# A change to a kernel

A Trainium2 kernel in raw Bass. Each change is traced through the code before it is run; then its result is given, and at the end why.

## The inputs

From the reference program:

~~~python
D_MODEL = 2048
BATCH = 1
SEQ = 256
DEPTH = 2
CHUNK = 64
N_MIXERS = 2
HEAD_DIM = 64
A_HEADS = D_MODEL // HEAD_DIM
A_KV_HEADS = A_HEADS // 8
A_GROUP = A_HEADS // A_KV_HEADS
A_WINDOW = 128
A_WINDOW_CHUNKS = A_WINDOW // CHUNK
A_BAND = A_WINDOW_CHUNKS * CHUNK
A_Q_DIM = A_HEADS * HEAD_DIM
A_KV_DIM = A_KV_HEADS * HEAD_DIM
A_IN_DIM = A_Q_DIM + 2 * A_KV_DIM
REL_BUCKETS = 32
REL_MAX_DISTANCE = 128
B_HEADS = D_MODEL // HEAD_DIM
B_DIM = B_HEADS * HEAD_DIM
B_IN_DIM = 3 * B_DIM + B_HEADS
B_Q_BLOCK = 128
FFN_HIDDEN = -(-8 * D_MODEL // (3 * 256)) * 256
N_A_LAYERS = (DEPTH + 1) // 2
N_B_LAYERS = DEPTH // 2
RMS_EPS = 1e-6
kernel_name = "hybrid_swa_sink_fox_trunk"
_drawn_inputs = setup_inputs
def setup_inputs(seed: int = 0) -> dict:
    key = jax.random.key(seed)
    keys = jax.random.split(key, 13)
    def nrm(k, shape, scale):
        return jax.random.normal(k, shape, jnp.float32) * scale
    x = nrm(keys[0], (BATCH, SEQ, D_MODEL), 1.0)
    w_qkv_a = nrm(keys[1], (N_A_LAYERS, D_MODEL, A_IN_DIM), D_MODEL ** -0.5)
    b_qkv_a = nrm(keys[2], (N_A_LAYERS, A_IN_DIM), 0.01)
    w_o_a = nrm(keys[3], (N_A_LAYERS, A_Q_DIM, D_MODEL), A_Q_DIM ** -0.5)
    b_o_a = nrm(keys[4], (N_A_LAYERS, D_MODEL), 0.01)
    sinks_a = nrm(keys[5], (N_A_LAYERS, A_HEADS), 0.5)
    rel_bias_table = nrm(keys[6], (REL_BUCKETS, A_HEADS), 0.5)
    w_in_b = nrm(keys[7], (N_B_LAYERS, D_MODEL, B_IN_DIM), D_MODEL ** -0.5)
    b_forget_b = jax.random.uniform(keys[8], (N_B_LAYERS, B_HEADS), jnp.float32, 1.0, 6.0)
    w_o_b = nrm(keys[9], (N_B_LAYERS, B_DIM, D_MODEL), B_DIM ** -0.5)
    w_gate_up = nrm(keys[10], (DEPTH, D_MODEL, 2 * FFN_HIDDEN), D_MODEL ** -0.5)
    w_down = nrm(keys[11], (DEPTH, FFN_HIDDEN, D_MODEL), FFN_HIDDEN ** -0.5)
    norm_gains = 1.0 + nrm(keys[12], (DEPTH, 4, D_MODEL), 0.02)
    return {"x": x, "w_qkv_a": w_qkv_a, "b_qkv_a": b_qkv_a, "w_o_a": w_o_a, "b_o_a": b_o_a,
            "sinks_a": sinks_a, "rel_bias_table": rel_bias_table, "w_in_b": w_in_b,
            "b_forget_b": b_forget_b, "w_o_b": w_o_b, "w_gate_up": w_gate_up,
            "w_down": w_down, "norm_gains": norm_gains}
def setup_inputs(seed=0):
    import zlib
    import numpy as np
    out = dict(_drawn_inputs(seed))
    spreads = {}
    factors = {'sinks_a': 8.0}
    for name, (base, spread) in spreads.items():
        noise = np.random.default_rng([zlib.crc32(name.encode()), seed]).standard_normal(out[name].shape)
        drawn = base * np.exp(spread * noise) if base else spread * noise
        out[name] = __import__('jax').numpy.asarray(drawn.astype(out[name].dtype))
    for name, factor in factors.items():
        out[name] = (out[name] * factor).astype(out[name].dtype)
    return out
~~~

## The kernel

This version passes the check below. Parts that the changes do not touch are left out, as marked.

~~~python
from contextlib import ExitStack
import numpy as np
import concourse.bass as bass
from concourse import mybir
F32 = mybir.dt.float32
F32R = mybir.dt.float32r
BF16 = mybir.dt.bfloat16
I32 = mybir.dt.int32
ALU = mybir.AluOpType
ACT = mybir.ActivationFunctionType
AX = mybir.AxisListType
P = 128
SEQ = 256
TT = SEQ // P
D = 2048
KT = D // P
HD = 64
HEADS = D // HD
GROUPS = 4
GH = HEADS // GROUPS
NC = 512
NB = D // NC
KC = 4
CPB = KT // KC
CHUNK_W = KC * NC
KV = D // 8
HID = 5632
HB = HID // NC
HT = HID // P
RAW = 4
# ... lines 31 to 33 left out
ONE = 1
CHUNK_TOK = 64
BUCKETS = 32
RELW = 3 * CHUNK_TOK
# ... lines 38 to 55 left out
    before = (k - 1) // 2 * (per_down + per_o)
# ... lines 57 to 68 left out
def hybrid_trunk(nc, x, w_qkv_a, b_qkv_a, w_o_a, b_o_a, sinks_a, rel_bias_table, w_in_b,
                 b_forget_b, w_o_b, w_gate_up, w_down, norm_gains, hot, out):
    rel_scratch = nc.dram_tensor("rel_scratch", [HEADS, CHUNK_TOK, RELW], F32, kind="Internal").ap()
    cum_scratch = nc.dram_tensor("cum_scratch", [HEADS, SEQ], F32, kind="Internal").ap()
    with ExitStack() as ctx:
        def sb(name, shape, dt=F32):
            return ctx.enter_context(nc.sbuf_tensor(name, shape, dt))
# ... lines 76 to 78 left out
        h_hi = sb("h_hi", [P, KT, SEQ], F32R)
        h_lo = sb("h_lo", [P, KT, SEQ], F32R)
        raw = sb("raw", [P, RAW, CHUNK_W])
        w_hi = sb("w_hi", [P, 2, CHUNK_W], F32R)
# ... lines 83 to 90 stand in the diff
        rel_sb = room[0:HEADS, 1, P:P + RELW]
        junk = sb("junk", [P, TT, 2, NC], BF16)
        ssq = sb("ssq", [P, TT, NB + 1])
        var = sb("var", [P, TT])
        half_var = sb("half_var", [P, TT])
        newton = sb("newton", [P, TT])
        bits = sb("bits", [P, TT], I32)
        r_post = sb("r_post", [P, TT])
        r_pre = sb("r_pre", [P, TT])
# ... lines 100 to 106 stand in the diff
            def asb(name, shape, dt=F32):
                return own.enter_context(nc.sbuf_tensor(name, shape, dt))
# ... lines 109 to 133 left out
        with ExitStack() as own:
# ... lines 135 to 139 left out
            d_hi = fsb("d_hi", [P, 2, SEQ], F32R)
            d_lo = fsb("d_lo", [P, 2, SEQ], F32R)
        bank = ctx.enter_context(nc.psum_tensor("bank", [P, 8, NC], F32))
# ... lines 143 to 146 left out
        hi_ready = sem("hi_ready")
        lo_ready = sem("lo_ready")
        chunk_used = sem("chunk_used")
        acc_done = sem("acc_done")
        acc_evac = sem("acc_evac")
        down_done = sem("down_done")
        dhi_ready = sem("dhi_ready")
        d_ready = sem("d_ready")
# ... lines 155 to 157 left out
        table_landed = sem("table_landed")
        ident_ready = sem("ident_ready")
        tri_ready = sem("tri_ready")
        gain_done = sem("gain_done")
        gain_ready = sem("gain_ready")
# ... lines 163 to 166 left out
        rel_done = sem("rel_done")
        rel_ready = sem("rel_ready")
        rel_stored = sem("rel_stored")
# ... lines 170 to 180 left out
        h_ready = by_token("h_ready")
# ... lines 182 to 184 left out
        ht_ready = [sem(f"ht_ready{t}") for t in range(TT)]
# ... lines 186 to 209 left out
        block = ctx.enter_context(nc.Block())
        def heads_of(b):
# ... lines 212 to 217 stand in the diff
                   + [(2, 2), (2, 3)] + [(3, c) for c in range(CPB)])
        o_end = {j: max(i for i, (j_, _) in enumerate(o_order) if j_ == j) + 1 for j in range(NB)}
        h_order = ((0, 0), (0, 1), (1, 0), (1, 1), (0, 2), (1, 2), (0, 3), (1, 3))
        def wait_m(eng, k, j, t, n_end):
            if t == 1 and j == NB - 1:
                eng.wait_ge(chunk_used, n_end)
            else:
                eng.wait_ge(m_done[t], m_seen(k, j, t))
        def wait_block(eng, b, n_end, t):
            if t == 0:
                eng.wait_ge(acc_done, b + 1)
            else:
                eng.wait_ge(chunk_used, n_end)
# ... lines 231 to 233 left out
        def _(sp):
            def load(n, src, slot, cols=NC, first=False):
                if not first:
                    sp.wait_ge(lo_ready, n - (RAW - 1))
# ... lines 238 to 282 left out
        def _(pool):
            for s in (*tr_free, *ht_ready, smax_ready, o_ready, pv_done, ht_done):
                pool.sem_inc(s, ONE)
            nc.gpsimd.memset(ident[:], 0.0).then_inc(ident_ready, 1)
            pool.dma_start(sinks[:], sinks_a.to_broadcast([P, HEADS])).then_inc(small_landed, 16)
            pool.dma_start(bfor[:], b_forget_b.to_broadcast([P, HEADS])).then_inc(small_landed, 16)
# ... lines 289 to 292 left out
            nc.gpsimd.memset(ssq[:, :, NB:NB + 1], EPS).then_inc(eps_ready, 1)
# ... lines 294 to 297 left out
            def bias_load(row, c0, b):
                if b is not None:
                    pool.wait_ge(acc_evac, 2 * b + 2)
                src = row[:, bass.ds(c0, NC)]
                pool.dma_start(bias_row[:], src.to_broadcast([P, NC])).then_inc(bias_landed, 16)
            def h_split(k, t, j):
# ... lines 304 to 310 stand in the diff
                    pool.wait_ge(s, v)
                pool.dma_start(gain_bc, norm_gains[layer, which:which + 1, :].to_broadcast([P, D]))\
                    .then_inc(post_landed, 16)
            bias_load(b_qkv_a, D, None)
            pool.wait_ge(rel_ready, 1)
            pool.dma_start(rel_scratch, rel_sb.unsqueeze(1).to_broadcast([HEADS, CHUNK_TOK, RELW]))\
                .then_inc(rel_stored, 16)
            for j in range(NB):
                for t in range(TT):
                    h_split(0, t, j)
            pool.wait_ge(rel_stored, 16)
            for t in range(TT):
                pool.wait_ge(h_ready[t], use_of(0, NB - 1))
            for half, place in enumerate(b_o_rows):
# ... lines 325 to 338 left out
            for g in range(1, GROUPS):
                pool.wait_ge(smax_ready, ONE + 3 * g)
# ... lines 341 to 375 left out
        def _(pe):
            def chunk(n, c, stat_hi, stat_lo, cols=NC, b0=0, evac=None, slots=(), opened=False, marked=True,
                      at=None, h_of=None):
                par = (c if at is None else at) % 2
                slots = list(slots) + [None] * 3
                first, last = c == 0 and not opened, c == CPB - 1
                pe.wait_ge(hi_ready, n + 1)
                def part_of(part, t):
                    for k in range(KC):
                        m = product(par, c, part, k, t, stat_hi, stat_lo, bank[:, b0 + t, 0:cols],
                                    start=first and part == 0 and k == 0,
                                    stop=last and part == 2 and k == KC - 1)
                    return m
                if not last:
                    for part in range(3):
                        if part == 2:
                            pe.wait_ge(lo_ready, n + 1)
                        for t in range(TT):
                            if h_of is not None:
                                wait_h(h_of, c, t, part)
                            if first and part == 0 and evac is not None:
                                pe.wait_ge(acc_evac, evac + t + 1)
                            m = part_of(part, t)
                        if part == 2:
                            m.then_inc(chunk_used, 1)
                        if slots[part]:
                            slots[part]()
                else:
                    for t in range(TT):
                        for part in range(3):
                            if h_of is not None:
                                wait_h(h_of, c, t, part)
# ... lines 408 to 419 stand in the diff
                st = (stat_hi, stat_lo, stat_hi)[part][:, KC * c + k, t * P:(t + 1) * P]
                return nc.tensor.matmul(acc, st, words, start=start, stop=stop)
            def wait_h(k, j, t, part):
                if part < 2:
                    pe.wait_ge((hhi_ready, h_ready)[part][t], use_of(k, j))
            def transposes(src, dst_bank, wait=None, done=None, blocks=4):
                for i in range(blocks):
                    m = nc.tensor.transpose(bank[:, dst_bank, i * P:(i + 1) * P], src[:, i * P:(i + 1) * P],
                                            ident[:])
                m.then_inc(done, 1)
            def x_transposes(k, j, t):
                if k:
# ... lines 432 to 448 stand in the diff
                    wait_h(k, c, t, part)
                    for i in range(KC):
# ... lines 451 to 477 stand in the diff
                    for t in range(TT):
                        x_transposes(k, 3, t)
                chunk(n + 2, 2, h_hi, h_lo, h_of=k, slots=(None, last_transposes))
# ... lines 481 to 483 left out
            def attention_slots(a, layer, g):
                def tr_q():
                    if layer == 0:
                        pe.wait_ge(acc_evac, 2 * (PHASES["a_q"][1] + g) + 2)
                    else:
                        pe.wait_ge(acc_evac, 2 * (PHASES["b_qkv"][1] + 3 * g))
                    for t in range(TT):
                        pe.wait_ge(tr_free[t], ONE + kt_uses(a, 0))
                        transposes(q_nat[:, t, :], TB + t, done=tr_done[t])
                def tr_k():
                    for t in range(TT):
                        pe.wait_ge(tr_free[t], ONE + kt_uses(a, 1))
# ... lines 496 to 502 left out
                def qk(b):
# ... lines 504 to 515 left out
                def tr_p(b):
# ... lines 517 to 521 left out
                def pv(b):
# ... lines 523 to 540 left out
                def tr_o(t):
                    pe.wait_ge(o_ready, ONE + 2 * a + t + 1)
                    pe.wait_ge(tr_free[t], ONE + kt_uses(a, 4 if t == 0 else 5))
                    transposes(o_nat[:, t, :], TB + t, done=tr_done[t])
                def both(*fs):
                    def run():
                        for f, *args in fs:
                            f(*args)
# ... lines 549 to 555 stand in the diff
                    return slots[3 * c:3 * c + 3]
                return slots[3 * c:3 * c + 2]
            def attended_block(n, b, a, layer, g):
                slots = attention_slots(a, layer, g)
# ... lines 560 to 562 left out
            def plain_block(n, b, cols=NC):
                for c in range(CPB):
                    chunk(n + c, c, h_hi, h_lo, cols=cols, evac=2 * (b - 1))
            def out_projection(n, b, layer):
                a = GROUPS * layer + GROUPS - 1
# ... lines 568 to 576 stand in the diff
                        if layer == 0:
# ... lines 578 to 589 stand in the diff
                for t in range(TT):
                    for i, (j, c) in enumerate(o_order[-2:]):
                        for part in range(3):
                            if t == 0 and part == 0:
                                pe.wait_ge(hi_ready, n + i + 1)
                            if t == 0 and part == 2:
                                pe.wait_ge(lo_ready, n + i + 1)
# ... lines 597 to 604 stand in the diff
                        m.then_inc(m_done[0], 1)
            def ffn(n_up, b_up, n_down, k, layer):
                def hidden_transpose(i, t):
                    pe.wait_ge(acc_evac, 2 * (b_up + 2 * i + 1) + t + 1)
                    pe.wait_ge(ht_ready[t], ONE + HB * layer + i)
                    transposes(hid_nat[:, t, :], TB + t, done=ht_done)
                def gate_up(i, first):
# ... lines 612 to 614 left out
                    else:
                        for c in range(CPB):
                            chunk(n + c, c, h_hi, h_lo, evac=2 * (b - 2),
                                  slots=(None, None, lambda: hidden_transpose(i - 1, 0)) if c == 0 else
                                  (lambda: hidden_transpose(i - 1, 1),) if c == 1 else ())
                    for c in range(CPB):
                        chunk(n + CPB + c, c, h_hi, h_lo, b0=2, evac=None if first else 2 * (b - 1))
# ... lines 622 to 631 stand in the diff
                    for part in range(3):
                        if part == 2:
                            pe.wait_ge(lo_ready, n + 1)
# ... lines 635 to 656 stand in the diff
                        steps = [(part, j) for part in range(3) for j in range(NB)]
                        if c == RAW - 1:
                            steps = [(0, j) for j in range(NB)] + [(part, j) for j in range(NB) for part in (1, 2)]
                        for s, (part, j) in enumerate(steps):
                            if t == 0 and s == 0:
                                pe.wait_ge(hi_ready, n + 1)
                                pe.wait_ge(d_ready, HT * layer + RAW * i + c + 1)
                            if t == 0 and part == 2 and j == 0:
                                pe.wait_ge(lo_ready, n + 1)
                            stop = c == RAW - 1 and part == 2
                            m = nc.tensor.matmul(bank[:, 2 * j + t, :],
                                                 (d_hi, d_lo, d_hi)[part][:, c % 2, t * P:(t + 1) * P],
                                                 (w_hi, w_hi, w_lo)[part][:, c % 2, NC * j:NC * (j + 1)],
# ... lines 670 to 685 stand in the diff
            with pe.Fori(1, GROUPS) as g:
                attended_block(n + CPB * g, b + g, g - 1, 0, g - 1)
# ... lines 688 to 709 left out
        def _(act):
            def split(n, c, words=CHUNK_W):
                if not (isinstance(n, int) and n < 2):
                    act.wait_ge(chunk_used, n - 1)
                act.wait_ge(landed[c % RAW], (n - c % RAW) * (16 // RAW) + 16)
                nc.scalar.activation(w_hi[:, c % 2, 0:words], raw[:, c % RAW, 0:words], ACT.Copy)\
                    .then_inc(hi_ready, 1)
# ... lines 717 to 723 stand in the diff
                    act.wait_ge(done, count - 2)
                nc.scalar.activation(junk[:, t, j % 2, :], src, ACT.Square, scale=D ** -0.5,
                                     accum_out=ssq[:, t, j:j + 1]).then_inc(done, 1)
            def x_squares(k, t, j):
                if k:
                    act.wait_ge(x_updated[t], m_use(k, j))
                else:
                    act.wait_ge(x_landed[j], 16)
                squares(xres[:, t, NC * j:NC * (j + 1)], t, j, xsq_done[t], use_of(k, j))
            def m_squares(k, t, j):
                squares(bank[:, 2 * j + t, :], t, j, sq_done[t], m_use(k, j))
            def boundary(n, k, words=None):
# ... lines 736 to 741 left out
                for j in range(first_j, NB):
                    if n < CHUNKS and j == max(first_j, 2):
                        h_round(k, 0, 0)
                    wait_m(act, k, j, 1, n)
# ... lines 746 to 753 stand in the diff
                    h_round(k, 1, j)
                    x_squares(k, 1, j)
                split(n + 2, 2)
                for j in range(2, NB):
# ... lines 758 to 762 left out
            def evac_copy(b, n_end, dst, cols=NC):
                for t in range(TT):
                    wait_block(act, b, n_end, t)
                    nc.scalar.activation(dst[:, t, 0:cols], bank[:, t, 0:cols], ACT.Copy, scale=r_pre[:, t:t + 1])\
                        .then_inc(acc_evac, 1)
            def attention(a, layer, g, evac):
                def out_q():
                    act.wait_ge(tr_done[0], 6 * a + 1)
                    nc.scalar.activation(q_t[:, :, 0:P], bank[:, TB, :].rearrange("p (i q) -> p i q", q=P),
                                         ACT.Copy, scale=HD ** -0.5).then_inc(tr_free[0], 1)
                def out_k():
                    act.wait_ge(tr_done[0], 6 * a + 2)
                    if layer == 0:
                        nc.scalar.activation(k_t[:, 0, 0:P], bank[:, TB, 0:P], ACT.Copy).then_inc(tr_free[0], 1)
                    else:
                        nc.scalar.activation(k_t[:, :, 0:P], bank[:, TB, :].rearrange("p (i q) -> p i q", q=P),
                                             ACT.Copy).then_inc(tr_free[0], 1)
# ... lines 780 to 792 left out
                def out_p(b):
                    act.wait_ge(tr_done[0], 6 * a + 3 + b + (1 if b == 2 else 0))
                    act.wait_ge(pv_done, ONE + 3 * a + b)
                    nc.scalar.activation(probs_t[:, 0, :], bank[:, TB, :], ACT.Copy).then_inc(tr_free[0], 1)
# ... lines 797 to 819 left out
            def ffn(n_up, b_up, n_down, k, layer):
# ... lines 821 to 826 left out
                def out_hidden(i):
                    act.wait_ge(ht_done, ONE + 2 * (HB * layer + i) + 1)
                    nc.scalar.activation(hid_t[:, bass.ds(KC * i, KC), 0:P],
                                         bank[:, TB, :].rearrange("p (i q) -> p i q", q=P), ACT.Copy)\
                        .then_inc(ht_ready[0], 1)
# ... lines 832 to 837 left out
                def d_round(i, c):
                    nc.scalar.activation(d_hi[:, c % 2, :], hid_t[:, bass.ds(RAW * i + c, 1), :], ACT.Copy)\
                        .then_inc(dhi_ready, 1)
# ... lines 841 to 843 left out
                with act.Fori(1, HB) as i:
                    n = n_up + 2 * CPB * i
                    for c in range(CPB):
                        split(n + c + 1, c + 1)
# ... lines 848 to 857 stand in the diff
                        d_round(i, c + 1)
                with act.Fori(0, HT // RAW - 1) as i:
                    for c in range(RAW):
                        down(i, c)
# ... lines 862 to 865 left out
            act.dma_start(hot_sb, hot).then_inc(table_landed, 16)
            act.dma_start(table_sb, rel_bias_table).then_inc(table_landed, 16)
            for t in range(TT):
                h_round(0, t, 0)
            split(0, 0)
            for c in range(CPB):
                split(c + 1, c + 1)
# ... lines 873 to 880 stand in the diff
            with act.Fori(1, GROUPS) as g:
                attended_block(n + CPB * g, g - 1, 0, g - 1)
# ... lines 883 to 915 left out
        def _(dve):
# ... lines 917 to 921 left out
            def split(n, c, words=CHUNK_W):
                dve.wait_ge(hi_ready, n + 1)
                nc.vector.tensor_tensor(w_lo[:, c % 2, 0:words], raw[:, c % RAW, 0:words],
                                        w_hi[:, c % 2, 0:words], ALU.subtract).then_inc(lo_ready, 1)
# ... lines 926 to 943 left out
            def gain_m(k, t, j):
                dve.wait_ge(sq_done[t], m_use(k, j))
                part = bank[:, 2 * j + t, :]
                nc.vector.tensor_tensor(part, part, gain_bc[:, NC * j:NC * (j + 1)], ALU.mult)\
                    .then_inc(gained[t], 1)
            def update_x(k, t, j):
                dve.wait_ge(gained[t], m_use(k, j))
                part = xres[:, t, NC * j:NC * (j + 1)]
                nc.vector.scalar_tensor_tensor(part, bank[:, 2 * j + t, :], r_post[:, t:t + 1], part,
                                               ALU.mult, ALU.add).then_inc(x_updated[t], 1)
# ... lines 954 to 962 stand in the diff
            def root_m(k, t):
                dve.wait_ge(sq_done[t], m_use(k, NB - 1))
                inverse_rms(r_post, (t,))
            def root_x(k):
                for t in range(TT):
                    dve.wait_ge(xsq_done[t], use_of(k, NB - 1))
                inverse_rms(r_pre, range(TT))
                nc.vector.memset(spare[:, 0:1], 0.0).then_inc(r_ready, 1)
            def boundary(n, k, words=None):
                after_down = k % 2 == 0
                if after_down:
                    dve.wait_ge(post_landed, 16 * k)
# ... lines 975 to 1011 stand in the diff
                wait_block(dve, b, n_end, t)
                nc.vector.scalar_tensor_tensor(dst[:, t, :], bank[:, t, :], r_pre[:, t:t + 1], bias_row[:],
                                               ALU.mult, ALU.add).then_inc(acc_evac, 1)
            def attention(a, layer, g, evac):
                def begin():
                    if layer == 0:
                        dup = v_nat[:, :, 0:P].rearrange("p t (u d) -> p t u d", u=2)
                        for u in range(2):
                            last = nc.vector.tensor_copy(dup[:, :, u, :], k_nat[:, :, bass.ds(HD * g, HD)])
                        last.then_inc(kdup_ready, 1)
                        nc.vector.tensor_copy(sink_g[:], sinks[:, bass.ds(GH * g, GH)]).then_inc(sink_ready, 1)
                def out_q():
                    dve.wait_ge(tr_done[1], 6 * a + 1)
                    nc.vector.tensor_scalar(q_t[:, :, P:SEQ], bank[:, TB + 1, :].rearrange("p (i q) -> p i q", q=P),
                                            HD ** -0.5, None, ALU.mult).then_inc(tr_free[1], 1)
                def out_k():
                    dve.wait_ge(tr_done[1], 6 * a + 2)
                    if layer == 0:
                        nc.vector.tensor_copy(k_t[:, 0, P:SEQ], bank[:, TB + 1, 0:P]).then_inc(tr_free[1], 1)
                    else:
                        nc.vector.tensor_copy(k_t[:, :, P:SEQ],
                                              bank[:, TB + 1, :].rearrange("p (i q) -> p i q", q=P))\
                            .then_inc(tr_free[1], 1)
                def bias_scores(b):
# ... lines 1036 to 1067 left out
                def denominators(b):
                    h0, h1 = heads_of(b)
                    dve.wait_ge(exp_done, 3 * a + b + 1)
                    den = rsum[:, b, h0:h1]
                    if layer == 0:
                        nc.vector.tensor_tensor(den, den, sinke[:, b, h0:h1], ALU.add).then_inc(den_ready, 1)
                        dve.wait_ge(den_ready, 3 * g + b + 1)
                    nc.vector.reciprocal(rden[:, min(b, 1), h0:h1], den).then_inc(rden_ready, 1)
                def out_p(b):
                    dve.wait_ge(tr_done[1], 6 * a + 3 + b)
                    dve.wait_ge(pv_done, ONE + 3 * a + b)
                    nc.vector.tensor_copy(probs_t[:, 1, :], bank[:, TB + 1, :]).then_inc(tr_free[1], 1)
                def out_attended(t):
                    dve.wait_ge(pv_done, ONE + 3 * a + (1 if t == 0 else 3))
                    dve.wait_ge(rden_ready, 3 * a + (1 if t == 0 else 3))
                    nc.vector.tensor_tensor(o_nat[:, t, :].rearrange("p (h d) -> p h d", d=HD),
                                            bank[:, O0 + t, :].rearrange("p (h d) -> p h d", d=HD),
                                            rden[:, t, :].unsqueeze(2).to_broadcast([P, GH, HD]), ALU.mult)\
                        .then_inc(o_ready, 1)
                def split_o(t):
                    dve.wait_ge(ahi_ready, 2 * a + t + 1)
                    tiles = bass.ds(4 * g, 4)
                    nc.vector.tensor_tensor(a_lo[:, tiles, t * P:(t + 1) * P],
# ... lines 1091 to 1100 stand in the diff
                for c in range(CPB):
                    split(n + c + 1, c + 1)
                    parts[c]()
            def out_projection(n, layer):
                attended_block(n, GROUPS * layer + GROUPS - 1, layer, GROUPS - 1)
                k = 2 * layer + 1
# ... lines 1107 to 1113 stand in the diff
            def ffn(n_up, b_up, n_down, k, layer):
                def swiglu(i):
                    for t in range(TT):
                        wait_block(dve, b_up + 2 * i + 1, n_up + 2 * CPB * (i + 1), t)
                        dve.wait_ge(acc_evac, 2 * (b_up + 2 * i) + 2)
                        dve.wait_ge(ht_done, ONE + 2 * (HB * layer + i))
                        nc.vector.scalar_tensor_tensor(hid_nat[:, t, :], bank[:, 2 + t, :], r_pre[:, t:t + 1],
                                                       gate[:, t, :], ALU.mult, ALU.mult)\
                            .then_inc(acc_evac, 1)
                def out_hidden(i):
                    dve.wait_ge(ht_done, ONE + 2 * (HB * layer + i) + 2)
                    nc.vector.tensor_copy(hid_t[:, bass.ds(KC * i, KC), P:SEQ],
                                          bank[:, TB + 1, :].rearrange("p (i q) -> p i q", q=P))\
                        .then_inc(ht_ready[1], 1)
                def d_split(i, c):
                    m = HT * layer + RAW * i + c
                    dve.wait_ge(dhi_ready, m + 1)
                    nc.vector.tensor_tensor(d_lo[:, c % 2, :], hid_t[:, bass.ds(RAW * i + c, 1), :],
                                            d_hi[:, c % 2, :], ALU.subtract).then_inc(d_ready, 1)
                def down(i, c, last=False):
                    if not last:
                        d_split(i, c + 1)
                        split(n_down + RAW * i + c + 1, c + 1)
# ... lines 1137 to 1139 left out
                with dve.Fori(1, HB) as i:
                    n = n_up + 2 * CPB * i
                    swiglu(i - 1)
                    for c in range(CPB):
                        split(n + c + 1, c + 1)
                        if c == 1:
# ... lines 1146 to 1177 stand in the diff
            dve.wait_ge(bias_landed, 32)
            for t in range(TT):
                evac_biased(b, n + CPB, q_nat, t)
            dve.wait_ge(small_landed, 32)
            with dve.Fori(1, GROUPS) as g:
                def evac(t):
                    dve.wait_ge(bias_landed, 16 * g + 32)
                    evac_biased(b + g, n + CPB * g + CPB, q_nat, t)
# ... lines 1186 to 1246 left out
~~~

## The check

Each version is built for the chip and then run in the instruction-level simulator with its race detector on. The run must end, and the outputs must be finite and agree with the reference within bounds. A version can fail by a data race, a semaphore race, a deadlock, NaN or inf, wrong values, a read of memory that it has not written, or a refusal by the build. The simulator fills memory that was never written with NaN and refuses most reads of bytes that still belong to an earlier tile.

## Change 1, to the kernel above

~~~diff
--- before.py
+++ after.py
@@ -83,8 +83,8 @@
         w_lo = sb("w_lo", [P, 2, CHUNK_W], F32R)
         ident = sb("ident", [P, P])
         gain_t = sb("gain_t", [P, P])
-        hf = sb("hf", [P, TT, NC])
-        room = sb("room", [P, TT, NC])
+        hf_ring = sb("hf", [P, 2, TT, NC])
+        room = hf_ring[:, 1]
         hot_sb = room[0:BUCKETS, 0, 0:RELW]
         gain_rows = room[:, 0, 2 * P:3 * P]
         table_sb = room[0:BUCKETS, 1, 0:HEADS]
@@ -100,7 +100,7 @@
         tri = sb("tri", [P, SEQ])
         bfor = sb("bfor", [P, HEADS])
         spare = sb("spare", [P, 4])
-        b_o_rows = (hf[0:1, :, :], room[0:1, :, :])
+        b_o_rows = hf_ring[0:1, 0], hf_ring[0:1, 1]
         wide = sb("wide", [P, GH, SEQ])
         gain_bc = wide[:, :, :].rearrange("p h k -> p (h k)")
         with ExitStack() as own:
@@ -212,6 +212,8 @@
             return ((0, GH), (0, GH // 2), (GH // 2, GH))[b]
         def use_of(k, j):
             return NB * k + j + 1
+        def hf_of(k, t, j):
+            return hf_ring[:, j % 2 if k else 0, t, :]
         def m_use(k, j):
             return NB * (k - 1) + j + 1
         o_order = ([(0, 0), (0, 1), (0, 2), (2, 0), (2, 1), (0, 3)] + [(1, c) for c in range(CPB)]
@@ -304,7 +306,7 @@
                 pool.wait_ge(hhi_ready[t], use_of(k, j))
                 nc.gpsimd.tensor_tensor(
                     h_lo[:, KC * j:KC * (j + 1), t * P:(t + 1) * P],
-                    hf[:, t, :].rearrange("p (k q) -> p k q", q=P),
+                    hf_of(k, t, j).rearrange("p (k q) -> p k q", q=P),
                     h_hi[:, KC * j:KC * (j + 1), t * P:(t + 1) * P], ALU.subtract).then_inc(h_ready[t], 1)
             def post_gain(layer, which, waits):
                 for s, v in waits:
@@ -408,12 +410,12 @@
                             if t == 0 and part == 2:
                                 pe.wait_ge(lo_ready, n + 1)
                             m = part_of(part, t)
+                            if part == 0 and slots[t]:
+                                slots[t]()
                         if t == TT - 1:
                             m.then_inc(chunk_used, 1)
                         elif marked:
                             m.then_inc(acc_done, 1)
-                        if slots[t]:
-                            slots[t]()
             def product(par, c, part, k, t, stat_hi, stat_lo, acc, start, stop, cols=None):
                 cols = acc.shape[-1]
                 words = (w_hi, w_hi, w_lo)[part][:, par, k * cols:(k + 1) * cols]
@@ -432,17 +434,22 @@
                     pe.wait_ge(x_updated[t], m_use(k, j))
                 elif t == 0:
                     pe.wait_ge(x_landed[j], 16)
-                    if j == 1:
+                    if j == 3:
                         pe.wait_ge(rel_ready, 1)
                 transposes(xres[:, t, NC * j:NC * (j + 1)], 2 * j + t, done=bt_done[t])
             def start_block():
                 def both_transposes(j):
                     for t in range(TT):
                         x_transposes(0, j, t)
+                def relative_bias():
+                    pe.wait_ge(table_landed, 32)
+                    nc.tensor.matmul(bank[0:HEADS, 7, 0:RELW], table_sb, hot_sb, start=True, stop=True)\
+                        .then_inc(rel_done, 1)
                 both_transposes(0)
                 for c in range(CPB):
                     chunk(c, c, h_hi, h_lo, h_of=0,
-                          slots=((lambda: both_transposes(c + 1)),) if c < CPB - 1 else ())
+                          slots=((lambda: both_transposes(c + 1)) if c < CPB - 1 else None,
+                                 relative_bias if c == 0 else None))
             def first_block(n, k):
                 def part_of(c, t, part):
                     pe.wait_ge((hi_ready, hi_ready, lo_ready)[part], n + c + 1)
@@ -451,27 +458,20 @@
                         m = product(c % 2, c, part, i, t, h_hi, h_lo, bank[:, t, :],
                                     start=c == 0 and part == 0 and i == 0, stop=False)
                     return m
-                after_down = k % 2 == 0
-                x_transposes(k, 1, 0)
-                for c in range(2):
-                    for part in range(2):
-                        part_of(c, 0, part)
-                if not after_down:
-                    x_transposes(k, 0, 1)
+                part_of(0, 0, 0)
+                part_of(0, 0, 1)
+                part_of(1, 0, 0)
+                x_transposes(k, 0, 1)
+                part_of(1, 0, 1)
+                part_of(0, 1, 0)
+                x_transposes(k, 1, 1)
+                part_of(0, 1, 1)
+                part_of(1, 1, 0)
+                part_of(1, 1, 1)
                 part_of(0, 0, 2)
-                if after_down:
-                    x_transposes(k, 0, 1)
-                else:
-                    x_transposes(k, 1, 1)
-                part_of(0, 1, 0)
-                part_of(0, 1, 1)
-                if after_down:
-                    x_transposes(k, 1, 1)
                 part_of(0, 1, 2).then_inc(chunk_used, 1)
-                part_of(1, 1, 0)
                 for t in range(TT):
                     x_transposes(k, 2, t)
-                part_of(1, 1, 1)
                 part_of(1, 0, 2)
                 part_of(1, 1, 2).then_inc(chunk_used, 1)
                 def last_transposes():
@@ -549,7 +549,7 @@
                     return run
                 return [both((tr_q,)), both((tr_k,)), both((qk, 0)),
                         None, both((qk, 1)), both((tr_p, 0)),
-                        both((qk, 2), (pv, 0)), both((tr_p, 1), (tr_o, 0)), both((pv, 1)),
+                        both((qk, 2), (pv, 0)), both((tr_p, 1)), both((pv, 1), (tr_o, 0)),
                         both((tr_p, 2)), both((pv, 2)), both((tr_o, 1))]
             def block_slots(slots, c):
                 if c < CPB - 1:
@@ -568,9 +568,7 @@
                 slots = attention_slots(a, layer, GROUPS - 1)
                 for i, (j, c) in enumerate(o_order[:-2]):
                     if c == 0:
-                        if j == 0:
-                            pe.wait_ge(acc_evac, 2 * b)
-                        elif j == 1:
+                        if j == 1:
                             pe.wait_ge(o_ready, ONE + 2 * a + 2)
                         elif j == 2:
                             pe.wait_ge(smax_ready, ONE + 3 * a + 3)
@@ -578,12 +576,15 @@
                             if j == 0:
                                 pe.wait_ge(b_o_landed, 16 * len(b_o_rows))
                             for t in range(TT):
+                                if j == 0:
+                                    pe.wait_ge(acc_evac, 2 * (b - 1) + t + 1)
                                 nc.tensor.matmul(bank[:, 2 * j + t, :], tri[0:1, P:SEQ], b_o_rows[j // 2][:, j % 2, :],
                                                  start=True, stop=False)
                     if j == 0:
                         pe.wait_ge(tr_free[0], ONE + kt_uses(GROUPS * layer + c, 5))
                         pe.wait_ge(tr_free[1], ONE + kt_uses(GROUPS * layer + c, 6))
                     chunk(n + i, c, a_hi, a_lo, b0=2 * j, at=i, opened=layer == 0, marked=False,
+                          evac=2 * (b - 1) if j == 0 else None,
                           slots=slots[3 * i:3 * i + 3])
                 k = 2 * layer + 1
                 n += len(o_order) - 2
@@ -597,8 +598,8 @@
                             for kt in range(KC):
                                 m = product(i, c, part, kt, t, a_hi, a_lo, bank[:, 2 * j + t, :], start=False,
                                             stop=i == 1 and part == 2 and kt == KC - 1)
-                            if t == 1 and i == 1 and part == 0:
-                                x_transposes(k, 0, 0)
+                            if t == 1 and i == 1 and part < 2:
+                                x_transposes(k, part, 0)
                         if t == 1:
                             m.then_inc(chunk_used, 1)
                     if t == 0:
@@ -622,10 +623,32 @@
                 gate_up(0, True)
                 with pe.Fori(1, HB) as i:
                     gate_up(i, False)
-                for t in range(TT):
-                    hidden_transpose(HB - 1, t)
-                pe.wait_ge(acc_evac, 2 * (b_up + 2 * HB))
-                def down(i, c, start, stop):
+                def down_first():
+                    def part_of(part, j):
+                        for t in range(TT):
+                            m = nc.tensor.matmul(bank[:, 2 * j + t, :], (d_hi, d_lo, d_hi)[part][:, 0, t * P:(t + 1) * P],
+                                                 (w_hi, w_hi, w_lo)[part][:, 0, NC * j:NC * (j + 1)],
+                                                 start=part == 0, stop=False)
+                        return m
+                    hidden_transpose(HB - 1, 0)
+                    pe.wait_ge(hi_ready, n_down + 1)
+                    pe.wait_ge(d_ready, HT * layer + 1)
+                    for part in range(2):
+                        for j in (0, 2):
+                            part_of(part, j)
+                        if part == 0:
+                            hidden_transpose(HB - 1, 1)
+                    for part in range(2):
+                        part_of(part, 1)
+                    for t in range(TT):
+                        pe.wait_ge(ht_ready[t], ONE + HB * (layer + 1))
+                    for part in range(2):
+                        part_of(part, 3)
+                    pe.wait_ge(lo_ready, n_down + 1)
+                    for j in range(NB):
+                        m = part_of(2, j)
+                    m.then_inc(chunk_used, 1)
+                def down(i, c):
                     n, m_ = n_down + RAW * i + c, HT * layer + RAW * i + c
                     pe.wait_ge(hi_ready, n + 1)
                     pe.wait_ge(d_ready, m_ + 1)
@@ -635,22 +658,19 @@
                         st = (d_hi, d_lo, d_hi)[part]
                         mv = (w_hi, w_hi, w_lo)[part]
                         for j in range(NB):
-                            if start and part == 0 and j == NB - 1:
-                                for t in range(TT):
-                                    pe.wait_ge(ht_ready[t], ONE + HB * (layer + 1))
                             for t in range(TT):
                                 m = nc.tensor.matmul(bank[:, 2 * j + t, :], st[:, c % 2, t * P:(t + 1) * P],
-                                                     mv[:, c % 2, NC * j:NC * (j + 1)],
-                                                     start=start and part == 0, stop=stop and part == 2)
+                                                     mv[:, c % 2, NC * j:NC * (j + 1)], start=False, stop=False)
                     m.then_inc(chunk_used, 1)
-                for c in range(RAW):
-                    down(0, c, c == 0, False)
+                down_first()
+                for c in range(1, RAW):
+                    down(0, c)
                 with pe.Fori(1, HT // RAW - 1) as i:
                     for c in range(RAW):
-                        down(i, c, False, False)
+                        down(i, c)
                 i = HT // RAW - 1
                 for c in range(RAW - 2):
-                    down(i, c, False, False)
+                    down(i, c)
                 for t in range(TT):
                     for c in range(RAW - 2, RAW):
                         n = n_down + RAW * i + c
@@ -670,16 +690,13 @@
                                                  start=False, stop=stop)
                             if stop and (t == 0 or j < NB - 1):
                                 m.then_inc(m_done[t], 1)
-                            if stop and t == 1 and j == 1 and layer == 0:
-                                x_transposes(k + 1, 0, 0)
+                            if stop and t == 1 and j < 2 and layer == 0:
+                                x_transposes(k + 1, j, 0)
                         if t == 1:
                             m.then_inc(chunk_used, 1)
             pe.wait_ge(ident_ready, 2)
             pe.wait_ge(gain_landed, 16)
-            nc.tensor.transpose(bank[:, 2, 0:P], gain_rows, ident[:]).then_inc(gain_done, 1)
-            pe.wait_ge(table_landed, 32)
-            nc.tensor.matmul(bank[0:HEADS, 3, 0:RELW], table_sb, hot_sb, start=True, stop=True)\
-                .then_inc(rel_done, 1)
+            nc.tensor.transpose(bank[:, 6, 0:P], gain_rows, ident[:]).then_inc(gain_done, 1)
             start_block()
             n, b = PHASES["a_q"]
             plain_block(n, b)
@@ -717,7 +734,7 @@
             def h_round(k, t, j):
                 act.wait_ge(hf_ready[t], use_of(k, j))
                 nc.scalar.activation(h_hi[:, KC * j:KC * (j + 1), t * P:(t + 1) * P],
-                                     hf[:, t, :].rearrange("p (k q) -> p k q", q=P), ACT.Copy)\
+                                     hf_of(k, t, j).rearrange("p (k q) -> p k q", q=P), ACT.Copy)\
                     .then_inc(hhi_ready[t], 1)
             def squares(src, t, j, done, count):
                 if j > 1:
@@ -746,8 +763,8 @@
                     m_squares(k, 1, j)
                 if n == CHUNKS:
                     return
+                h_round(k, 0, 1)
                 split(n + 1, 1)
-                h_round(k, 0, 1)
                 for j in range(2):
                     x_squares(k, 0, j)
                 for j in range(2):
@@ -848,10 +865,12 @@
                         if c == 1:
                             out_hidden(i - 1)
                     up_block(i)
+                for t in range(TT):
+                    act.wait_ge(ht_ready[t], ONE + HB * layer + 1)
+                d_round(0, 0)
                 out_hidden(HB - 1)
                 for t in range(TT):
                     act.wait_ge(ht_ready[t], ONE + HB * (layer + 1))
-                d_round(0, 0)
                 def down(i, c, last=False):
                     if not last:
                         split(n_down + RAW * i + c + 1, c + 1)
@@ -873,8 +892,11 @@
                 if c < CPB - 1:
                     for t in range(TT):
                         h_round(0, t, c + 1)
-                for t in range(TT):
-                    x_squares(0, t, c)
+                    for t in range(TT):
+                        x_squares(0, t, c)
+                if c == CPB - 2:
+                    for t in range(TT):
+                        x_squares(0, t, c + 1)
             n = PHASES["a_q"][0]
             for c in range(CPB):
                 split(n + c + 1, c + 1)
@@ -954,9 +976,11 @@
             def gain_h(k, t, j):
                 col = (k // 2 * 4 + k % 2 * 2) * KT + KC * j
                 dve.wait_ge(bt_done[t], use_of(k, j))
-                if j:
+                if k == 0 and j:
                     dve.wait_ge(h_ready[t], use_of(k, j - 1))
-                nc.vector.tensor_tensor(hf[:, t, :].rearrange("p (k q) -> p k q", q=P),
+                elif j > 1:
+                    dve.wait_ge(h_ready[t], use_of(k, j - 2))
+                nc.vector.tensor_tensor(hf_of(k, t, j).rearrange("p (k q) -> p k q", q=P),
                                         bank[:, 2 * j + t, :].rearrange("p (k q) -> p k q", q=P),
                                         gain_t[:, col:col + KC].unsqueeze(2).to_broadcast([P, KC, P]),
                                         ALU.mult).then_inc(hf_ready[t], 1)
@@ -975,37 +999,34 @@
                     for j in range(NB - 1):
                         gain_m(k, 0, j)
                 root_m(k, 0)
+                update_x(k, 0, 0)
+                update_x(k, 0, 1)
+                gain_h(k, 0, 0)
+                gain_h(k, 0, 1)
                 if after_down:
-                    update_x(k, 0, 0)
-                    update_x(k, 0, 1)
                     gain_m(k, 1, 0)
-                else:
-                    update_x(k, 0, 0)
-                    update_x(k, 0, 1)
-                gain_h(k, 0, 0)
-                split(n, 0)
-                gain_h(k, 0, 1)
                 root_m(k, 1)
                 update_x(k, 1, 0)
                 if after_down:
                     gain_m(k, 1, 1)
-                else:
-                    update_x(k, 1, 1)
                 gain_h(k, 1, 0)
-                if after_down:
-                    update_x(k, 1, 1)
-                split(n + 1, 1)
-                gain_h(k, 1, 1)
+                update_x(k, 1, 1)
                 if after_down:
                     gain_m(k, 1, 2)
-                for j in range(2, NB):
-                    for t in range(TT):
-                        if j == NB - 1:
-                            gain_m(k, t, j)
-                        update_x(k, t, j)
-                    for t in range(TT):
-                        gain_h(k, t, j)
-                    split(n + j, j)
+                gain_h(k, 1, 1)
+                split(n, 0)
+                for t in range(TT):
+                    update_x(k, t, 2)
+                split(n + 1, 1)
+                for t in range(TT):
+                    gain_h(k, t, 2)
+                split(n + 2, 2)
+                for t in range(TT):
+                    gain_m(k, t, 3)
+                    update_x(k, t, 3)
+                for t in range(TT):
+                    gain_h(k, t, 3)
+                split(n + 3, 3)
                 root_x(k)
                 split(n + NB, NB, (words or {}).get(NB, CHUNK_W))
             def evac_biased(b, n_end, dst, t):
@@ -1091,10 +1112,11 @@
                                             bank[:, TB + t, :].rearrange("p (i q) -> p i q", q=P),
                                             a_hi[:, tiles, t * P:(t + 1) * P], ALU.subtract)\
                         .then_inc(tr_free[t], 1)
-                return [lambda: (out_q(), out_k(), bias_scores(0)),
+                return [lambda: (out_k(), bias_scores(0)),
                         lambda: (bias_scores(1), denominators(0), out_p(0)),
                         lambda: (out_attended(0), bias_scores(2), out_p(1), denominators(1), split_o(0)),
-                        lambda: (denominators(2), out_p(2), evac(0), out_attended(1), evac(1), split_o(1))], begin
+                        lambda: (denominators(2), out_p(2), evac(0), out_attended(1), evac(1), split_o(1))], \
+                    lambda: (begin(), out_q())
             def attended_block(n, a, layer, g, evac=lambda t: None):
                 parts, begin = attention(a, layer, g, evac)
                 begin()
@@ -1107,7 +1129,7 @@
                 for i in range(CPB + 1, len(o_order)):
                     split(n + i, i % RAW)
                     for j in range(NB - 1):
-                        if i == o_end[j] + 2 or i == len(o_order) - 1 and i < o_end[j] + 2:
+                        if i == o_end[j] + 2:
                             dve.wait_ge(post_landed, 16 * k)
                             for t in range(TT):
                                 gain_m(k, t, j)
@@ -1146,32 +1168,33 @@
                             out_hidden(i - 1)
                     for c in range(CPB):
                         split(n + CPB + c + 1, c + 1)
+                d_split(0, 0)
                 swiglu(HB - 1)
                 out_hidden(HB - 1)
-                d_split(0, 0)
                 with dve.Fori(0, HT // RAW - 1) as i:
                     for c in range(RAW):
                         down(i, c)
                 for c in range(RAW):
                     down(HT // RAW - 1, c, last=c == RAW - 1)
             dve.wait_ge(gain_done, 1)
-            nc.vector.tensor_copy(gain_t[:], bank[:, 2, 0:P]).then_inc(gain_ready, 1)
-            dve.wait_ge(rel_done, 1)
-            nc.vector.tensor_copy(rel_sb, bank[0:HEADS, 3, 0:RELW]).then_inc(rel_ready, 1)
+            nc.vector.tensor_copy(gain_t[:], bank[:, 6, 0:P]).then_inc(gain_ready, 1)
             dve.wait_ge(gain_ready, 1)
             for t in range(TT):
                 gain_h(0, t, 0)
             split(0, 0)
-            for c in range(CPB):
+            for c in range(CPB - 1):
+                if c == 0:
+                    dve.wait_ge(rel_done, 1)
+                    nc.vector.tensor_copy(rel_sb, bank[0:HEADS, 7, 0:RELW]).then_inc(rel_ready, 1)
+                for t in range(TT):
+                    gain_h(0, t, c + 1)
                 split(c + 1, c + 1)
-                if c < CPB - 1:
-                    for t in range(TT):
-                        gain_h(0, t, c + 1)
             dve.wait_ge(eps_ready, 1)
             root_x(0)
             dve.wait_ge(bias_landed, 16)
             for t in range(TT):
                 evac_biased(0, CPB, k_nat, t)
+            split(CPB, CPB)
             n, b = PHASES["a_q"]
             for c in range(CPB):
                 split(n + c + 1, c + 1)
~~~

### Trace

1. Hunks in order.
- `hf_ring` [P,2,TT,NC] replaces `hf` and `room`; `room` is slot 1.
- `b_o_rows` becomes the two slots.
- `hf_of` picks slot `j % 2`, or slot 0 for k=0; Pool's `h_split` reads through it.
- PE's last chunk runs its slot after part 0 of each t.
- `x_transposes` for k=0 waits for `rel_ready` at j=3, not j=1.
- `start_block` gains `relative_bias` (bank 7, `table_sb`, `hot_sb`, `rel_done`) as slot 1 of chunk 0.
- `first_block` is reordered. `tr_o(0)` goes after `pv(1)`.
- `out_projection` waits for `acc_evac` per t; its tail adds `x_transposes(k,1,0)`.
- ffn gains `down_first`, opening banks in the order 0,1,4,5, then 2,3, then 6,7. The down tail adds a transpose.
- The gain transpose moves from bank 2 to bank 6, and the relative bias matmul leaves the preamble.
- ACT: `h_round`, squares and `d_round(0, 0)` are reordered.
- DVE: `gain_h` waits for j-2 when k>0; boundary order, `out_q`, the gain condition, `d_split(0, 0)` and the start sequence (`rel_sb` copy after `split(0, 0)`) change.

2. Space and views. Per partition `hf` and `room` took 4096 bytes each; the ring takes 2·2·512·4 = 8192. There is no growth. `hot_sb` is slot 1, row 0, words 0 to 191; `gain_rows` is row 0, words 256 to 383; `table_sb` is row 1, words 0 to 31; `rel_sb` is row 1, words 128 to 319. They are disjoint, and k=0 writes only slot 0 through `hf_of`, so the late matmul still finds its table. Closed by `if k else 0`.

3. Are banks 6 and 7 free for the start? The gain transpose writes bank 6, DVE copies it with `gain_ready`, and the relative bias goes into bank 7, copied with `rel_ready`. The next writers are `x_transposes(0, 3, t)`, in chunk 2's slot 0. The `rel_ready` wait at j=3, t=0 covers bank 7, and also bank 6, because DVE waits for `gain_ready` before it goes on to the `rel_sb` copy. That wait closes both banks, provided it can be reached.

4. Can `rel_ready` be reached? PE issue order now is: gain transpose, `both_transposes(0)`, then `chunk(0, 0, ..., h_of=0)`. With c=0 and `last` false the branch runs `for part in range(3)`, and for each t calls `wait_h(h_of, c, t, part)`, then `part_of`, then after the t loop `slots[part]()`.
- Part 0: waits for `hhi_ready[t]` ≥ use_of(0,0) = 1. ACT's `h_round(0, t, 0)` gives it after DVE's `gain_h(0, t, 0)`. Slot 0 then runs `both_transposes(1)`, banks 2 and 3, needing only `x_landed[1]`.
- Part 1: waits for `(hhi_ready, h_ready)[1][t]`, that is `h_ready[0]` ≥ 1 and `h_ready[1]` ≥ 1.
- Only after part 1 does slot 1 run: `relative_bias`, which increments `rel_done`.

5. Who raises `h_ready`? The printed increment is Pool's `h_split`, `.then_inc(h_ready[t], 1)`. Could it be primed? The `pool.sem_inc(s, ONE)` list holds `tr_free`, `ht_ready`, `smax_ready`, `o_ready`, `pv_done`, `ht_done`, but not `h_ready`; and its waits carry no `ONE +` offset, unlike those of the primed semaphores. So the first value comes from Pool's first `h_split` for each t.

6. Where does Pool stand then? Its program, which the diff leaves alone here, reads `bias_load(b_qkv_a, D, None)`, `pool.wait_ge(rel_ready, 1)`, the DMA into `rel_scratch`, and then `for j ... for t ... h_split(0, t, j)`. So `h_split(0, 0, 0)` is behind `rel_ready` ≥ 1. The waits sit in one instruction stream, so nothing later on Pool can overtake.

7. Who raises `rel_ready`? DVE: `gain_h(0, t, 0)`, `split(0, 0)`, then for c=0 `dve.wait_ge(rel_done, 1)` and the `rel_sb` copy with `.then_inc(rel_ready, 1)`. `rel_done` comes from PE's `relative_bias` alone. The circle:
- PE waits for `h_ready[0]` ≥ 1 (value 0) before chunk 0 part 1, ahead of `relative_bias`.
- Pool waits for `rel_ready` ≥ 1 (value 0) before any `h_split`.
- DVE waits for `rel_done` ≥ 1 (value 0) before `rel_ready`.
Before the change the matmul stood ahead of `start_block`, so nothing on PE preceded `rel_done` except landed tables. Could the TensorE reorder window free the matmul? The Trainium skill's TensorE page says only LDWEIGHTS is pulled ahead and that MATMULs stay in program order; a wait on the stream holds what follows. Nothing breaks the circle.

8. Could anything else fail sooner? What runs before the stop includes the gain transpose, the x transposes for j=0 and 1, the gain copy, `gain_h` into slot 0, ACT's `h_round` and splits, part 0 of chunk 0. ACT continues to `h_round(0, t, 1)`, which waits for `hf_ready[t]` ≥ use_of(0, 1) = 2, and DVE has raised it only to 1. `gain_h(0, t, 0)` reads banks 0 and 1 after `bt_done`. Product banks 0 and 1 then get `start=True` after `hhi_ready`, which follows the `gain_h` reads. None of these collide.

9. Remaining places, briefly. Ring reuse for k>0: `gain_h` at j=2 waits for `h_ready` of use_of(k, 0) before rewriting slot 0, and `h_split` itself waits for `hhi_ready`, so both readers are done. First writes at j=0 and 1 follow the previous boundary's last uses, since the chain through `x_updated` and the transposes needs that block's products; for k=1 the `b_o_rows` readers precede the transposes on PE, and `bt_done` covers them.

10. `down_first`: banks 0,1,4,5 open after `hidden_transpose(HB - 1, 0)`, whose `acc_evac` wait for up block t=0 lies behind the gate evacuation. Banks 2 and 3 open after the t=1 transpose, whose wait covers the last swiglu read. Banks 6 and 7 wait for `ht_ready`, assuming TB is 6; its definition is left out. `d_round(0, 0)` waits for `ht_ready` of the first hidden block, which covers tile 0. DVE's `d_split(0, 0)` needs `dhi_ready`, and ACT issues `d_round` before `out_hidden(HB - 1)`, so no circle appears there.

11. `tr_o(0)` still follows `tr_p(1)` and precedes `tr_p(2)`, so the `kt_uses` counts keep their order. `out_q` in `begin` still precedes `out_k`. No second fault stands out.

12. Weighing: the circle among PE, Pool and DVE is closed on every schedule, in the first chunk, and everything ahead of it looks ordered. The forecast is a hang at the start, with PE on `h_ready`, Pool on `rel_ready` and DVE on `rel_done`. The only doubt is an unseen increment of `h_ready`, which its offset-free counts argue against.

Verdict before the run: it deadlocks (chance of passing: 3 in 100).

### Result

The version deadlocked.

~~~text
DeadlockException: Deadlock detected!
simulate(): machine quiescent with 47 timeline(s) still parked — deadlock:
  core 0 I-5281: parked on SemWait { wait: SyncWait { sync_type: semaphore, id: 143, ant_name: Some("hf_ready0"), wait_mode: sem_ge_imm, wait_value: Some(2), wait_reg: None }, receive_overhead_ns: 8 }
  core 0 I-595: parked on SemWait { wait: SyncWait { sync_type: semaphore, id: 128, ant_name: Some("rel_ready"), wait_mode: sem_ge_imm, wait_value: Some(1), wait_reg: None }, receive_overhead_ns: 8 }
  core 0 I-6501: parked on SemWait { wait: SyncWait { sync_type: semaphore, id: 127, ant_name: Some("rel_done"), wait_mode: sem_ge_imm, wait_value: Some(1), wait_reg: None }, receive_overhead_ns: 7 }
  core 0 I-790: parked on SemWait { wait: SyncWait { sync_type: semaphore, id: 147, ant_name: Some("h_ready0"), wait_mode: sem_ge_imm, wait_value: Some(1), wait_reg: None }, receive_overhead_ns: 29 }
[cut]
~~~

## Trying a fix

Step 7 found this fault: in the cut message, I-790 parks on h_ready0 ≥ 1, I-595 on rel_ready ≥ 1 and I-6501 on rel_done ≥ 1. The matmul must precede part 1's wait, so it belongs in slot 0; Pool's order can stay.

~~~diff
--- before.py
+++ after.py
@@ -449,6 +449,6 @@
                 for c in range(CPB):
                     chunk(c, c, h_hi, h_lo, h_of=0,
-                          slots=((lambda: both_transposes(c + 1)) if c < CPB - 1 else None,
-                                 relative_bias if c == 0 else None))
+                          slots=((lambda: (both_transposes(c + 1), relative_bias() if c == 0 else None)),)
+                          if c < CPB - 1 else ())
             def first_block(n, k):
                 def part_of(c, t, part):
~~~

Part 0 of chunk 0 needs only hhi_ready and hi_ready, so rel_done, rel_ready and then h_ready can follow before part 1. Banks 6 and 7 stay guarded by the j=3 wait, and no count changes. The risk is a second fault in the reordered boundaries or down_first, hidden until now; the printed waits there look ordered, but some lines are left out. Chance of passing: 85 in 100.

The patched version passed the check.

The run confirms that `relative_bias` in slot 0 opens the circle and that no second fault hid behind it in the simulator; the patched version was not run on a chip. The patch cures the fault and gives up only the matmul's place after part 1. "Must precede" holds only while Pool's order stays: Pool could instead issue its j=0 `h_split` calls before its `rel_ready` wait.

## Why change 1 failed

The deciding rule comes from the code: each stream's waits hold its later instructions, so a producer placed behind a wait cannot help to satisfy it. The Trainium skill's hang page lists unsatisfiable waits as a cause.

In the passing kernel the relative bias matmul stood before `start_block()`, so its signal did not depend on Pool's splits. A chip would hang as well (not run).

The trace in hindsight. The forecast was right, by the real cause. Steps 4 to 7 decided it, with step 6 placing `h_split` behind `rel_ready`.

Step 7 is false in "nothing on PE preceded `rel_done` except landed tables": `pe.wait_ge(ident_ready, 2)`, `pe.wait_ge(gain_landed, 16)` and the gain transpose also stood ahead. None needs `h_ready`, so the conclusion holds.

The message settles the doubt about an unseen increment: `h_ready0` never reached 1. It also fits step 8's ACT stop.

Step 10 assumed TB is 6, on a left-out line, and said so. The trace named no second fault, and the patched version showed none.

To carry over. When a producing instruction is moved later in one engine's stream, list every wait now ahead of it, and check that the engine that satisfies each is not held before it does so, directly or through other engines, by that producer's semaphore.
